# A change to a kernel

A Trainium2 kernel in Tile. Each change is traced through the code before it is run; then its result is given, and at the end why.

## The inputs

From the reference program:

~~~python
D_MODEL = 1024
BATCH = 1
SEQ = 256
DEPTH = 2
N_MIXERS = 2
N_MLSTM = (DEPTH + 1) // 2
N_HGRN = DEPTH // 2
CHUNK = 64
M_HEADS = 8
M_DV = D_MODEL // M_HEADS
M_DQK = M_DV // 2
M_QK = M_HEADS * M_DQK
M_V = M_HEADS * M_DV
M_PROJ = 2 * M_QK + 2 * M_V + 2 * M_HEADS
CONV_K = 4
IGATE_CAP = 15.0
HG_EXPAND = 128
HG_HEADS = D_MODEL // HG_EXPAND
HG_DK = HG_EXPAND
HG_DV = D_MODEL // HG_HEADS
HG_PROJ = 2 * HG_HEADS * HG_DK + 2 * D_MODEL
D_FF = 2816
N_EXPERTS = 8
TOP_K = 2
D_FF_EXPERT = D_FF // 2
EPS = 1e-6
NEG = -1e30
F_FLOOR = 1e-30
DEPTH_2 = 1
MEM_LEN = 256
MOBA_HEADS = 8
MOBA_HEAD_DIM = 64
MOBA_BLOCK = 256
MOBA_TOPK = 3
FOX_HEADS = 8
FOX_HEAD_DIM = 64
MEM_HEADS = 4
MEM_HEAD_DIM = 128
Q_BLOCK = 128
ROPE_THETA = 500000.0
ROPE_FRACTION_DIV = 4
N_BRANCHES = 3
D_FF_2 = ((-((-8 * D_MODEL) // 3)) + 255) // 256 * 256
NORM_EPS = 1e-6
MOBA_WIDTH = MOBA_HEADS * MOBA_HEAD_DIM
FOX_WIDTH = FOX_HEADS * FOX_HEAD_DIM
MEM_WIDTH = MEM_HEADS * MEM_HEAD_DIM
def setup_inputs(seed=0):
    out = dict(first_inputs(seed))
    for name, value in second_inputs(seed + 1).items():
        if name != "x":
            out[name + "_2"] = value
    return out
def setup_inputs(seed=0):
    import zlib
    import numpy as np
    out = dict(_drawn_inputs(seed))
    spreads = {}
    factors = {'norm1_w': 3.685,
     'norm2_w': 2.859,
     'm_i_bias': 8.0,
     'm_conv_b': 8.0,
     'm_norm_w': 6.537,
     'h_norm_w': 4.588,
     'g_q_moba_2': 4.199,
     'g_k_moba_2': 5.651,
     'g_q_fox_2': 4.697,
     'g_k_fox_2': 4.615,
     'g_q_mem_2': 8.0,
     'g_k_mem_2': 8.0,
     'g_mem_2': 5.847,
     'b_forget_2': 32.272}
    for name, (base, spread) in spreads.items():
        noise = np.random.default_rng([zlib.crc32(name.encode()), seed]).standard_normal(out[name].shape)
        drawn = base * np.exp(spread * noise) if base else spread * noise
        out[name] = jnp.asarray(drawn.astype(out[name].dtype))
    for name, factor in factors.items():
        out[name] = (out[name] * factor).astype(out[name].dtype)
    return out
~~~

## The kernel

This version passes the check below. Parts that the changes do not touch are left out, as marked.

~~~python
from collections import deque
from contextlib import ExitStack, contextmanager
from functools import partial
import numpy as np
import concourse.bacc as bacc
import concourse.bass as bass
import concourse.tile as tile
from concourse import mybir
from concourse.bass_utils import run_bass_kernel_spmd
F32 = mybir.dt.float32
F32R = mybir.dt.float32r
BF16 = mybir.dt.bfloat16
I32 = mybir.dt.int32
U32 = mybir.dt.uint32
AF = mybir.ActivationFunctionType
ALU = mybir.AluOpType
AX = mybir.AxisListType
P = 128
S = 256
D = 1024
DC = D // P
EPS = 1e-6
WHOLE = {0, 1, 2, 12}
FF = 2816
NE = 8
FFE = 1408
BIG = 1e30
TINY = 2.0 ** -60
def _cols(v):
    v = np.asarray(v).reshape(-1, P)
    return np.ascontiguousarray(v.T)
def _padcol(v):
    out = np.zeros((P, 1), np.float32)
    out[: v.shape[0], 0] = v
    return out
def _constants():
# ... lines 37 to 52 left out
    for n in range(7):
        L = 1 << n
# ... lines 55 to 76 left out
_CST, _CSTOFF = _constants()
def _vectors(i):
    parts = {
# ... lines 80 to 94 left out
        "gq_fox": _cols(np.tile(i["g_q_fox_2"][0], 2)),
        "gk_fox": _cols(np.tile(i["g_k_fox_2"][0], 2)),
# ... lines 97 to 106 left out
    return np.ascontiguousarray(np.concatenate(list(parts.values()), axis=1)), off
def _by_chunk(w):
    return np.ascontiguousarray(np.asarray(w).reshape(DC, P, -1).transpose(1, 0, 2).reshape(P, -1))
def _gate_weights(w):
    out = np.zeros((D, 40), np.float32)
    out[:, 0:8] = w[:, 3072:3080]
    out[:, 32:40] = w[:, 3080:3088]
    return _by_chunk(out)
def _transposed(x):
    return np.ascontiguousarray(np.asarray(x).reshape(S, DC, P).transpose(2, 1, 0).reshape(P, DC * S))
class Kernel:
    def __init__(self, ctx, tc, a, voff, out, tap=None):
# ... lines 119 to 121 left out
        pool = lambda name, **k: ctx.enter_context(tc.tile_pool(name=name, bufs=1, **k))
# ... lines 123 to 129 left out
        self.tiles, self.wide = 0, False
# ... lines 131 to 133 left out
    def t(self, pool, shape, tag, bufs=1, dt=F32):
        self.uid += 1
        return pool.tile(shape, dt, tag=tag, name=f"{tag}_{self.uid}", bufs=bufs)
    def bank(self, tag="ps"):
        return self.t(self.pp, [P, 512], tag, 4)
    def mm(self, out, l, r, start):
        self.last_mm = self.nc.tensor.matmul(out, l, r, start=start, stop=True, skip_group_check=True).ins
    def mm3(self, out, l, r, start):
        self.mm(out, l[0], r[0], start)
        if len(l) == 1:
            return
        self.mm(out, l[0], r[1], False)
        self.mm(out, l[1], r[0], False)
    def act(self, out, in_, f, **k):
        return self.nc.scalar.activation(out, in_, f, **k)
    def stt(self, out, in0, scalar, in1, op0, op1):
        return self.nc.vector.scalar_tensor_tensor(out, in0=in0, scalar=scalar, in1=in1, op0=op0, op1=op1)
    def tt(self, out, a, b, op):
        return self.nc.vector.tensor_tensor(out, a, b, op=op)
    def ts(self, out, a, s1, op0, s2=None, op1=None):
        if op1 is None:
            self.nc.vector.tensor_scalar(out, a, s1, None, op0=op0)
        else:
            self.nc.vector.tensor_scalar(out, a, s1, s2, op0=op0, op1=op1)
    def split(self, hi, lo, src):
        return self.act(hi, src, AF.Copy), self.tt(lo, src, hi.bitcast(F32), ALU.subtract)
    def raw(self, src, tag="raw"):
        t = self.t(self.wp, list(src.shape), tag, self.raws[tag])
        self.last_dma = self.nc.sync.dma_start(t, src).ins
        return t
    def tiles_t(self, w, c0, n=512, nk=DC):
        wv = w.rearrange("(k p) n -> p k n", p=P)
        return [wv[:, k0 : k0 + 4, c0 : c0 + n] for k0 in range(0, nk, 4)]
# ... lines 167 to 169 left out
        def ffn(wg, wu, wd, n):
            late = []
            for c0 in range(0, n, 512):
                m = min(512, n - c0)
                yield from t(wg, c0, m) + t(wu, c0, m) + late
                wv = wd.rearrange("(f p) n -> p f n", p=P)
                late = [wv[:, f : min(f + 2, (c0 + m) // P), :] for f in range(c0 // P, (c0 + m) // P, 2)]
            yield from late
        def columns(name, *starts):
            for c0 in starts:
                yield from t(a[name], c0)
# ... lines 181 to 195 left out
    def load(self):
        src = next(self.plan, None)
        if src is not None:
            self.tiles += 1
            self.loaded.append(self.raw(src, "raw2" if self.wide and self.tiles % 3 == 0 else "raw"))
        return src is not None
    def prepare(self, n):
        while len(self.ready) < n and (self.loaded or self.load()):
            self.ready.append(self.parts(self.loaded.popleft()))
    def weights(self, ahead=True):
        self.prepare(1)
        hl = self.ready.popleft()
        if ahead:
            self.prepare(self.depth)
        return hl
    @contextmanager
    def behind(self, *instructions):
        with ExitStack() as es:
            for ins in instructions:
                es.enter_context(self.tc.issue_after(ins))
            yield
    def parts(self, raw):
        self.taken += 1
        if self.taken - 1 in WHOLE:
            return (raw,)
        first = self.hold.pop() if self.hold else ()
        return self.parts_of(raw, first if isinstance(first, tuple) and first else (first, first))
    def parts_of(self, raw, behind):
        shape = list(raw.shape)
        hi = self.t(self.wp, shape, "whi", 3, F32R)
        lo = self.t(self.wp, shape, "wlo", 3, F32R)
        n = shape[1]
        step = max(1, n // 2)
        for k, first in zip(range(0, n, step), behind):
            with self.behind(*first):
                self.split(hi[:, k : k + step, :], lo[:, k : k + step, :], raw[:, k : k + step, :])
        return hi, lo
    def cst(self, name):
        g, o, n = _CSTOFF[name]
        return self.csts[g][:, o : o + n]
    def load_cst(self, pool, g):
        src = self.a[f"cst_{g}"]
        self.csts[g] = self.t(pool, list(src.shape), f"cst_{g}")
        self.nc.scalar.dma_start(self.csts[g], src)
    def vec(self, name, lo=0, n=None):
        o, w = self.voff[name]
        return self.vect[:, o + lo : o + lo + (n or w - lo)]
# ... lines 243 to 255 left out
    def like(self, hl, act, k):
        return [x[:, k, :] for x in act] if len(hl) == 2 else (self.full[:, k, :],)
    def proj_t(self, act, n=512, nk=DC, between=None, ends=None):
        nb = n // P
        banks = [self.bank("acc").rearrange("p (a s) -> p a s", a=2) for _ in range((nb + 1) // 2)]
# ... lines 261 to 263 left out
            def product(k, cb):
                return (
                    banks[cb // 2][:, cb % 2, :],
                    [x[:, k, cb * P : (cb + 1) * P] for x in hl],
                    self.like(hl, act, k0 + k),
                    k0 + k == 0 and cb % 2 == 0,
                )
# ... lines 271 to 280 left out
        return banks
    def proj_tok(self, act, between=None):
        banks = [self.bank("acc") for _ in range(2)]
        for k0 in (0, 4):
            hl = self.weights()
            for k in range(4):
                for tt in range(2):
                    self.mm3(
                        banks[tt],
                        [x[:, tt * P : (tt + 1) * P] for x in self.like(hl, act, k0 + k)],
                        [x[:, k, :] for x in hl],
                        k0 + k == 0,
                    )
                if between:
                    between(0.25)
        return banks
# ... lines 297 to 310 left out
    def mean_rsqrt(self, pool, sums, n, tag):
        v = self.t(pool, list(sums.shape), tag + "v", 2)
        self.ts(v, sums, 1.0 / n, ALU.mult, EPS, ALU.add)
        return self.rsqrt(pool, v, tag)
    def spread(self, out, col, start):
        self.mm(out, col.to_broadcast([P, P]), self.cst("ident"), start)
    def token_sums(self, out, sq, start, by=None):
        by = self.cst("ones")[:, 0:1] if by is None else by
        for tt in range(2):
            self.mm(out[:, tt, :], sq[:, tt * P : (tt + 1) * P], by, start and tt == 0)
    def stat_begin(self, tag="ps", second=None, together=6):
        self.second, self.together = second, together
        self.stbank = self.bank(tag)
        self.st = self.stbank[:, 0 : 2 if second is None else 4].rearrange("p (a b) -> p a b", a=2)
        self.stn = 0
    def stat_add(self, chunk, c=0):
        self.square(chunk, c)()
    def square(self, chunk, c=0):
        n, self.stn = self.stn, self.stn + 1
        together, by = (self.together, None) if self.second is None else (1, self.second[:, c, :])
        sq = self.t(self.tp, [P, S], "sq", 4)
        self.act(sq, chunk, AF.Square)
        if n < together:
            if n > 0:
                self.last_add = self.nc.gpsimd.tensor_tensor(sq, self.squares, sq, op=ALU.add).ins
            self.squares = sq
            if n < together - 1:
                return lambda: None
        return lambda: self.token_sums(self.st, sq, n == together - 1, by)
    def stat_end(self, busy=False):
        r = self.stat_tokens()
        if busy:
            self.idle_products(5)
        ps = self.stat_spread(r)
        if busy:
            with self.behind(self.last_mm):
                self.idle_products(3)
        return ps
    def idle_products(self, n):
        for _ in range(n):
            self.mm(self.stbank[:, S:], self.cst("ident"), self.x[:, 0, :], True)
    def stat_tokens(self):
        n = 1 if self.second is None else 2
        v = self.t(self.tp, [P, 2, n], f"st{n}v", 2)
        self.ts(v[:, :, 0], self.st[:, :, 0], 1.0 / D, ALU.mult, EPS, ALU.add)
        if n == 2:
            self.ts(v[:, :, 1], v[:, :, 0], EPS, ALU.mult)
            self.stt(v[:, :, 1], self.st[:, :, 1], 1.0 / D, v[:, :, 1], ALU.mult, ALU.add)
        return self.rsqrt(self.tp, v, f"st{n}")
    def stat_spread(self, r):
        n = r.shape[2]
        ps = self.bank()[:, : n * S].rearrange("p (a s) -> p a s", a=n)
        for i in reversed(range(n)):
            for tt in range(2):
                self.spread(ps[:, i, tt * P : (tt + 1) * P], r[:, tt, i : i + 1], i == n - 1 and tt == 0)
        return ps[:, 0, :] if n == 1 else ps
    def act_tiles(self):
        return [self.t(self.cp, [P, DC, S], "act_hi", 1, F32R), self.t(self.cp, [P, DC, S], "act_lo", 1, F32R)]
# ... lines 369 to 386 left out
    def scaled(self, x, g, tiles=None):
        hi, lo = tiles or self.act_tiles()
        for c in range(DC):
            self.act(hi[:, c, :], x[:, c, :], AF.Copy, scale=g[:, c : c + 1])
            last = self.stt(lo[:, c, :], x[:, c, :], g[:, c : c + 1], hi[:, c, :].bitcast(F32), ALU.mult, ALU.subtract)
        self.last_normed = [last.ins]
        self.hold = [] if tiles else [[last.ins]] * 3
        return hi, lo
    def held_factor(self, ps):
        r = self.t(self.rest, [P, S], "factor")
        self.act(r, ps, AF.Copy)
        return r
    def ada_tile(self, layer, j, tag="raw2"):
        w = self.t(self.wp, [P, 2, D], tag, self.raws[tag])
        self.nc.sync.dma_start(w, self.a["ada_w"][layer, 2 * j : 2 * j + 2].rearrange("c p k -> p c k"))
        o = layer * 48 + 2 * j
        with self.behind(*self.ada_behind):
            for i in range(2):
                last = self.nc.vector.scalar_tensor_tensor(
                    w[:, i, :], in0=w[:, i, :], scalar=1.0, in1=self.cond, op0=ALU.mult, op1=ALU.mult,
                    accum_out=self.mod[:, o + i : o + i + 1],
                )
            self.tt(self.mod[:, o : o + 2], self.mod[:, o : o + 2], self.vec("ada_b", o, 2), ALU.add)
        return last.ins
    def ada_until(self, n):
        while self.ada_now < n:
            self.ada_tile(self.ada_now // 24, self.ada_now % 24)
            self.ada_now += 1
    def ada_step(self, amount):
        self.ada_owed += amount
        while self.ada_owed >= 1:
            self.ada_owed -= 1
            self.ada_until(min(self.ada_now + 1, 48))
# ... lines 420 to 424 left out
        def normed(chunks):
            for c in chunks:
                t = self.t(self.tp, [P, S], "sq", 4)
                self.stt(t, x[:, c, :], g[:, c : c + 1], r, ALU.mult, ALU.mult)
                self.act(self.full[:, c, :], t, AF.Identity, bias=shift[:, c : c + 1])
        for j in range(4):
            self.ada_tile(0, j, "raw2" if j % 2 else "raw")
            last = self.ada_tile(0, 4 + j, "raw")
# ... lines 433 to 448 left out
    def mod_part(self, layer, i):
        o = layer * 48 + i * 8
        return self.mod[:, o : o + 8]
    def gain(self, layer, i, w):
        g = self.t(self.cp, [P, 8], f"gain{layer}{i}", 1)
        self.stt(g, self.mod_part(layer, i), 1.0, w, ALU.add, ALU.mult)
        return g
    def resid(self, ps, c, gate):
        chunk = self.x[:, c, :]
        if gate is None:
            resid = self.tt(chunk, ps, chunk, ALU.add)
        else:
            resid = self.stt(chunk, ps, gate[:, c : c + 1], chunk, ALU.mult, ALU.add)
        self.last_resid = resid.ins
        return self.square(chunk)
    def out_proj(self, act, gate, between=None, also=None):
        self.stat_begin()
        self.depth = 2
        def chunk(ps, c):
            sums = self.resid(ps, c, gate)
            def products():
                if also:
                    also(c)
                sums()
            return products
        for g in range(2):
            self.proj_t(act, between=between, ends=lambda banks, cb: chunk(banks[cb // 2][:, cb % 2, :], 4 * g + cb))
    def ffn(self, act, gate=None, between=None, factor=None):
# ... lines 477 to 484 left out
                def product(j, cb):
                    return (
                        down[0][cb // 2][:, cb % 2, :],
                        [x[:, j, cb * P : (cb + 1) * P] for x in hl],
                        hs[i + j],
                        first and i + j == 0 and cb % 2 == 0,
                    )
# ... lines 492 to 505 left out
        with self.tc.tile_pool(name="ffn", bufs=1) as pool:
# ... lines 507 to 549 left out
    def conditions(self, pool):
        self.cond = self.t(pool, [P, D], "cond")
        for half in range(2):
            ps = self.bank()
            for i in range(4):
                self.spread(ps[:, i * P : (i + 1) * P], self.vec("c", half * 4 + i, 1), i == 0)
            self.act(self.cond[:, half * 512 : (half + 1) * 512], ps, AF.Silu)
    def load_small(self, pool, name, plain=False):
        src = self.a[name]
        n = src.shape[1] // DC
        w = self.t(pool, [P, DC * n], name)
        self.nc.scalar.dma_start(w, src)
        if plain:
            return (w.rearrange("p (k n) -> p k n", k=DC),)
        hl = [self.t(pool, [P, DC, n], name + x, 1, F32R) for x in "hl"]
        with self.behind(*self.last_normed):
            self.split(*[x.rearrange("p k n -> p (k n)") for x in hl], w)
        return hl
    def small(self, out, hl, act):
        for k in range(DC):
            self.mm3(out, [x[:, k, :] for x in hl], self.like(hl, act, k), k == 0)
    def head_norm(self, pool, banks, heads, dst, scale, gain=None, by=None):
        nc = self.nc
        hd = 512 // heads
        ss = self.t(pool, [P, 2, heads], f"ss{heads}", 2)
        for tt in range(2):
            sq = self.t(self.tp, [P, 512], "sg", 2)
            square = self.act(sq, banks[tt], AF.Square, scale=1.0 if by is None else by[:, tt, :])
            total = nc.vector.tensor_reduce(ss[:, tt, :], sq.rearrange("p (h d) -> p h d", h=heads), axis=AX.X, op=ALU.add)
        self.last_squares = square.ins, total.ins
        r = self.mean_rsqrt(pool, ss, hd, f"r{heads}")
        if by is not None:
            self.tt(r, r, by.to_broadcast([P, 2, heads]), ALU.mult)
        for tt in range(2):
            y = self.t(self.tp, [P, 512], "h", 2)
            yv = y.rearrange("p (h d) -> p h d", h=heads)
            self.tt(yv, banks[tt].rearrange("p (h d) -> p h d", h=heads), r[:, tt, :].unsqueeze(2).to_broadcast([P, heads, hd]), ALU.mult)
            if gain is not None:
                self.tt(yv, yv, gain.unsqueeze(1).to_broadcast([P, heads, hd]), ALU.mult)
                tab = lambda n: self.cst(n)[:, tt * 8 : tt * 8 + 8].unsqueeze(1).to_broadcast([P, heads, 8])
                a, b, c, d = (self.t(pool, [P, heads, 8], n) for n in ("ra", "rb", "rc", "rd"))
                x1, x2 = yv[:, :, 0:8], yv[:, :, 8:16]
# ... lines 592 to 598 left out
            for c in range(4):
                nc.tensor.transpose(ps[:, c * P : (c + 1) * P], y[:, c * P : (c + 1) * P], self.cst("ident"))
            self.act(dst[:, :, tt * P : (tt + 1) * P], ps.rearrange("p (c t) -> p c t", c=4), AF.Copy, scale=scale)
    def run(self):
        nc, a, tc = self.nc, self.a, self.tc
# ... lines 604 to 606 left out
        with tc.tile_pool(name="cond", bufs=1) as pool:
# ... lines 608 to 612 left out
            with tc.tile_pool(name="mlstm", bufs=1) as mlstm:
# ... lines 614 to 630 left out
            with tc.tile_pool(name="hgrn", bufs=1) as hgrn:
                act = self.normed(x, self.stat_end(True), self.gain(1, 1, self.vec("n1", 8, 8)), self.mod_part(1, 0))
                act = self.hgrn(hgrn, act)
            self.ada_until(48)
        self.wide = False
        with tc.tile_pool(name="moe", bufs=1) as pool:
            kv = self.ctx.enter_context(tc.tile_pool(name="memkv", bufs=1, side="right"))
            self.mk = self.t(kv, [P, 4, S], "mk")
            self.mv = self.t(kv, [P, 2, 512], "mv")
            self.route_begin(pool)
            mem = self.memory_norm(pool)
            self.out_proj(act, self.mod_part(1, 2), also=self.route_add)
            self.tap("x3", x)
            self.moe(pool, mem)
        self.wide = False
        self.tap("x4", x)
        self.rest = self.ctx.enter_context(tc.tile_pool(name="rest", bufs=1, side="right"))
        g = self.t(self.rest, [P, 8], "gmix")
        self.tt(g, self.vec("final"), self.vec("g_mix"), ALU.mult)
        act = self.scaled(x, g)
        by = self.t(self.rest, [P, 2, 2], "by")
        nc.vector.tensor_copy(by, self.stat_tokens())
        self.attention(act, by)
        self.tap("x5", x)
        act = self.scaled(x, self.vec("g_ffn"))
        with self.behind(*self.last_normed):
            r = self.stat_tokens()
        down = self.ffn(act, factor=lambda: self.held_factor(self.stat_spread(r)))
        ov = self.out.rearrange("p (c s) -> p c s", c=DC)
        for b in range(4):
            self.tt(x[:, 2 * b : 2 * b + 2, :], down[b], x[:, 2 * b : 2 * b + 2, :], ALU.add)
            nc.sync.dma_start(ov[:, 2 * b : 2 * b + 2, :], x[:, 2 * b : 2 * b + 2, :])
    def memory_norm(self, pool):
        m = self.raw(self.a["memT"].rearrange("p (c s) -> p c s", c=DC))
        self.stat_begin()
        for c in range(DC):
            self.stat_add(m[:, c, :])
        tiles = [self.t(pool, [P, DC, S], n, 1, F32R) for n in ("yeh", "yel")]
        return self.scaled(m, self.vec("g_mem"), tiles), self.stat_tokens()
    def memory(self, pool, act, by):
        keys = self.proj_tok(act)
        products = self.last_mm
        self.head_norm(pool, keys, 4, self.mk, self.vec("gk_mem"), by=by)
        E = mybir.EngineType
        for engine, last in zip((E.PE, E.SP, E.Activation, E.DVE), (products, self.last_dma) + self.last_squares):
            with self.behind(last):
                self.tc.mark_branch_hint_location("overflow", "LikelyTaken", [engine])
        for tt, bank in enumerate(self.proj_tok(act)):
            self.act(self.mv[:, tt, :], bank, AF.Copy, scale=by[:, tt, :])
    def log_sigmoid(self, pool, f, tag):
        e = self.t(pool, [8, S], tag + "e")
        out = self.t(pool, [8, S], tag + "o")
        self.stt(e, f, -1.0, f, ALU.mult, ALU.max)
        self.act(e, e, AF.Exp, scale=-1.0)
        self.act(e, e, AF.Ln, bias=self.one[:8, 0:1])
        self.stt(out, f, 0.0, e, ALU.min, ALU.subtract)
        return out
    def two_rows(self, pool, rows, tag):
        both = self.t(pool, [P, S], tag, 1, F32R)
        self.nc.gpsimd.memset(both.bitcast(F32), 0.0)
        self.act(both[0:8, :], rows, AF.Copy)
        self.tt(both[32:40, :], rows, both[0:8, :].bitcast(F32), ALU.subtract)
        return both
    def row(self, out, both, h, start):
        self.mm(out, self.pick[:, h : h + 1].to_broadcast([P, P]), both, start)
    def running_sum(self, out, in_):
        n = in_.shape[0]
        self.nc.vector.tensor_tensor_scan(out, self.one[:n, :], in_, 0.0, op0=ALU.mult, op1=ALU.add)
    def mlstm(self, pool, act):
        nc, a = self.nc, self.a
        self.load_cst(pool, "mlstm")
        gate_w = self.load_small(pool, "gate_w", True)
        q = self.t(pool, [P, 4, S], "q")
        k = self.t(pool, [P, 4, S], "k")
        v = self.t(pool, [P, 2, D], "v")
        so = self.t(pool, [P, DC, S], "so")
        num = self.t(pool, [P, DC, S], "num")
        work = deque()
        def step(f):
            self.ada_step(f * 1.1)
            if work:
                work.popleft()()
        def convolved(g, dst):
            for b, bank in enumerate(self.proj_t(act, between=step if g else None)):
                for j in range(2):
                    cb = g * 4 + b * 2 + j
                    y = self.t(pool, [P, S], "conv", 2)
                    src = bank[:, j, :]
                    tap = lambda n: self.vec("conv_w", n * 8 + cb, 1)
                    self.act(y, src, AF.Identity, scale=tap(3), bias=self.vec("conv_b", cb, 1))
                    for n in range(3):
                        d = 3 - n
                        self.stt(y[:, d:], src[:, : S - d], tap(n), y[:, d:], ALU.mult, ALU.add)
                    self.act(dst[:, b * 2 + j, :], y, AF.Silu)
# ... lines 725 to 728 left out
        li, fp, bsum, u, mrun, floor = (row(n) for n in ("li", "fp", "bsum", "u", "mrun", "floor"))
        self.ts(li, gp[0:8, :S], self.vec("i_bias")[:8, :], ALU.add)
        nc.vector.tensor_copy(fp, gp[32:40, :S])
        self.ts(fp, fp, self.vec("f_bias")[:8, :], ALU.add)
        self.act(li, li, AF.Tanh, scale=1.0 / 15.0)
        lf = self.log_sigmoid(pool, fp, "lf")
        self.running_sum(bsum, lf)
        self.stt(u, li, 15.0, bsum, ALU.mult, ALU.subtract)
        nc.vector.tensor_tensor_scan(mrun, u, u, 0.0, op0=ALU.max, op1=ALU.max)
        self.tt(floor, bsum, mrun, ALU.add)
        self.act(floor, floor, AF.Exp, scale=-1.0)
        cols = self.t(pool, [P, 2, 2, 8], "cols")
        cps = self.bank()
        for n, src in enumerate((u, floor)):
            for sc in range(2):
                o = n * 16 + sc * 8
                nc.tensor.transpose(cps[:, o : o + 8], src[:, sc * P : (sc + 1) * P], self.cst("ident")[:8, :8])
        nc.vector.tensor_copy(cols.rearrange("p a b c -> p (a b c)"), cps[:, :32])
        low = self.cst("low")
        decay = []
        mrows = self.two_rows(pool, mrun, "mrows")
        def decay_of(h):
            pm = self.bank()
            self.row(pm[:, :S], mrows, h, True)
            e = self.t(pool, [P, 384], "e", 8)
            self.stt(e[:, 0:S], pm[:, :S], cols[:, 0, 0, h : h + 1], low, ALU.subtract, ALU.max)
            self.stt(e[:, S:384], pm[:, P:S], cols[:, 0, 1, h : h + 1], low[:, :P], ALU.subtract, ALU.max)
            self.act(e, e, AF.Exp, scale=-1.0)
            decay.append(e)
        work.extend(partial(decay_of, h) for h in range(8))
        convolved(1, k)
        probs = []
        def scores_of(c):
            pair = [(self.bank(), q[o : o + 64, c, :], k[o : o + 64, c, :]) for o in (0, 64)]
            for ps, qh, kh in pair:
                self.mm(ps[:, 0:S], kh[:, 0:P], qh, True)
            for ps, qh, kh in pair:
                self.mm(ps[:, S : S + P], kh[:, P:S], qh[:, P:S], False)
            for ps, qh, kh in pair:
                p = decay[len(probs)]
                self.stt(p, ps[:, :384], 0.125, p, ALU.mult, ALU.mult)
                probs.append(p)
        for c in range(4):
            work.extend(([lambda: None] * 3 if c == 0 else [lambda: None]) + [partial(scores_of, c)])
        for g in range(2):
            for tt, bank in enumerate(self.proj_tok(act, between=step)):
                self.act(v[:, tt, g * 512 : (g + 1) * 512], bank, AF.Copy)
        sums = self.bank()[:, :32].rearrange("p (n a h) -> p n a h", n=2, a=2)
        def values_of(h):
            p = probs[h]
            pn = self.bank()
            vh = v[:, :, h * P : (h + 1) * P]
            self.mm(pn[:, :S], vh[:, 0, :], p[:, :S], True)
            self.mm(pn[:, P:S], vh[:, 1, :], p[:, S:384], False)
            self.token_sums(sums[:, 0, :, h : h + 1], p[:, :S], h == 0)
            self.mm(sums[:, 0, 1, h : h + 1], p[:, S:384], self.cst("ones")[:, 0:1], False)
            sq = self.t(self.tp, [P, S], "sq", 4)
            self.act(sq, pn[:, :S], AF.Square)
            self.token_sums(sums[:, 1, :, h : h + 1], sq, False)
            self.last_num = self.act(num[:, h, :], pn[:, :S], AF.Copy, scale=self.vec("m_norm", h, 1)).ins
        work.extend(partial(values_of, h) for h in range(8))
        def gates(g):
            banks = self.proj_t(act, between=step)
            with self.tc.issue_after(self.last_num):
                for b, bank in enumerate(banks):
                    self.act(so[:, g * 4 + b * 2 : g * 4 + b * 2 + 2, :], bank, AF.Sigmoid)
# ... lines 795 to 815 left out
    def lower_bounds(self):
        self.lb, gam, inv, self.oml = (self.t(self.cp, [P, 8], n) for n in ("lb", "gam", "inv", "oml"))
        self.tt(gam, self.vec("lb"), self.vec("lb"), ALU.subtract)
        self.act(gam, gam, AF.Exp)
        self.nc.vector.reciprocal(inv, gam)
        self.tt(gam, gam, inv, ALU.mult)
        self.tt(self.lb, gam, gam, ALU.subtract)
        self.ts(self.oml, self.lb, -1.0, ALU.mult, 1.0, ALU.add)
    def hgrn(self, pool, act):
# ... lines 825 to 855 left out
        def queries(between=None):
            q = self.t(pool, [P, 4, S], "q", 2)
            for b, bank in enumerate(self.proj_t(act, between=between)):
                self.act(q[:, 2 * b : 2 * b + 2, :], bank, AF.Silu)
            return q
        def scores(q, k, bc, at, cr):
# ... lines 862 to 869 left out
            for n in range(8):
                L = 1 << n
# ... lines 872 to 928 left out
        def tiles():
            return self.t(pool, [P, 4, 2, P], "aT", 2), self.t(pool, [P, 4, P], "cross")
# ... lines 931 to 933 left out
        def step(amount):
            self.ada_step(amount)
            owed[0] += 2.25 * amount
            while owed[0] >= 1 and todo:
                owed[0] -= 1
                if next(todo[0], "end") == "end":
                    todo.popleft()
# ... lines 941 to 943 left out
        for g in range(2):
            for tt, bank in enumerate(self.proj_tok(act, between=step)):
                self.act(v[:, tt, g * 512 : (g + 1) * 512], bank, AF.Copy)
        hi, lo = self.act_tiles()
        y = outputs(0, *ac[0])
        for g in range(2):
            banks = self.proj_t(act, between=step)
            while todo:
                step(1)
            for b, bank in enumerate(banks):
                sl, to = slice(2 * b, 2 * b + 2), slice(4 * g + 2 * b, 4 * g + 2 * b + 2)
                sg = self.t(pool, [P, 2, S], "sgate", 2)
# ... lines 956 to 962 left out
    def route_begin(self, pool):
        nc = self.nc
        g, shift = self.gain(1, 4, self.vec("n2", 8, 8)), self.mod_part(1, 3)
        both = self.t(pool, [P, 4, 512], "late_w").rearrange("p a b -> p (a b)")
        self.gdiag = both[:, :D].rearrange("p (c n) -> p c n", c=DC)
        self.srow = both[:, D:]
        self.gw = self.t(self.cp, [P, DC, 8], "gw")
        nc.gpsimd.tensor_tensor(self.gw, self.router_w, g.unsqueeze(2).to_broadcast([P, DC, 8]), op=ALU.mult)
        for c in range(DC):
            nc.gpsimd.tensor_tensor(self.gdiag[:, c, :], self.cst("ident"), g[:, c : c + 1].to_broadcast([P, P]), op=ALU.mult)
        for half in range(2):
            ps = self.bank()
            for i in range(4):
                self.spread(ps[:, i * P : (i + 1) * P], shift[:, 4 * half + i : 4 * half + i + 1], i == 0)
            self.act(self.srow[:, half * 512 : half * 512 + 512], ps, AF.Copy)
        ps = self.bank()
        self.lgp = ps[:, :16].rearrange("p (a e) -> p a e", a=2)
        for c in range(DC):
            self.mm(ps[:, 16:24], shift[:, c : c + 1].to_broadcast([P, P]), self.router_w[:, c, :], c == 0)
        self.sw = self.t(self.cp, [P, 8], "sw")
        self.act(self.sw, ps[:, 16:24], AF.Copy)
    def route_add(self, c):
        for tt in range(2):
            self.mm(self.lgp[:, tt, :], self.x[:, c, tt * P : (tt + 1) * P], self.gw[:, c, :], False)
    def moe(self, pool, mem):
        nc, a, tc = self.nc, self.a, self.tc
        lg = self.t(pool, [P, 2, 8], "lg")
        xps = []
        for half in range(2):
            for tt in range(2):
                ps = self.bank("acc" if half else "ps")
                for c in range(4):
                    cc = half * 4 + c
# ... lines 996 to 998 left out
        for tt in range(2):
            self.stt(lg[:, tt, :], self.lgp[:, tt, :], r[:, tt, :], self.sw, ALU.mult, ALU.add)
        xt = [self.t(pool, [P, 2, D], n, 1, F32R) for n in ("xth", "xtl")]
        sm = lambda tag, shape=(P, 2, 8): self.t(pool, list(shape), tag)
        bcast = lambda x: x.unsqueeze(2).to_broadcast([P, 2, 8])
        desc = self.cst("desc").unsqueeze(1).to_broadcast([P, 2, 8])
        eq, oh1, oh2, l2 = (sm(n) for n in ("eq", "oh1", "oh2", "l2"))
        m1, m2, mx = (sm(n, (P, 2)) for n in ("m1", "m2", "mx"))
        def first_max(l, m, oh):
            nc.vector.tensor_reduce(m, l, axis=AX.X, op=ALU.max)
            self.tt(eq, l, bcast(m), ALU.is_ge)
            self.tt(eq, eq, desc, ALU.mult)
            nc.vector.tensor_reduce(mx, eq, axis=AX.X, op=ALU.max)
            self.tt(oh, eq, bcast(mx), ALU.is_equal)
        first_max(lg, m1, oh1)
        self.stt(l2, oh1, -3e38, lg, ALU.mult, ALU.add)
        first_max(l2, m2, oh2)
        mask, gate, pos, tmp = (sm(n) for n in ("mask", "gate", "pos", "tmp"))
        routed = self.tt(mask, oh1, oh2, ALU.add).ins
        pps = self.bank()
        self.mm(pps[:, 0:8], self.cst("before"), mask[:, 0, :], True)
        self.mm(pps[:, 8:16], self.cst("before"), mask[:, 1, :], False)
        self.mm(pps[:, 8:16], self.cst("ones"), mask[:, 0, :], False)
        self.mm(pps[:, 16:24], self.cst("ones"), mask[:, 0, :], False)
        self.mm(pps[:, 16:24], self.cst("ones"), mask[:, 1, :], False)
        nc.vector.tensor_copy(pos.rearrange("p a b -> p (a b)"), pps[:, :16])
        most = sm("most", (P, 1))
        mosti = self.t(pool, [P, 1], "mosti", 1, I32)
        nc.vector.tensor_reduce(most, pps[:, 16:24], axis=AX.X, op=ALU.max)
        nc.vector.tensor_copy(mosti, most)
        for n, ps in enumerate(xps):
            half, tt = n // 2, n % 2
            sl = slice(half * 512, half * 512 + 512)
            t = self.t(self.tp, [P, 512], "h", 2)
            self.stt(t, ps, r[:, tt, :], self.srow[:, sl], ALU.mult, ALU.add)
            self.split(xt[0][:, tt, sl], xt[1][:, tt, sl], t)
        e2, w1, w2 = (sm(n, (P, 2)) for n in ("e2", "w1", "w2"))
        self.tt(e2, m2, m1, ALU.subtract)
        self.act(e2, e2, AF.Exp)
        self.ts(w1, e2, 1.0, ALU.add)
        nc.vector.reciprocal(w1, w1)
        self.tt(w2, w1, e2, ALU.mult)
        self.tt(gate, oh1, bcast(w1), ALU.mult)
        self.tt(tmp, oh2, bcast(w2), ALU.mult)
        self.tt(gate, gate, tmp, ALU.add)
        self.wide = True
        self.hold = [[routed], []]
        self.memory(pool, *mem)
        self.depth = 1
        while len(self.loaded) < 2:
            self.load()
        over = nc.values_load(mosti[0:1, 0:1], min_val=0, max_val=S)
        self.hold = []
        with tc.If(over > P, label="overflow"):
            late = self.t(pool, [P, 2, 8], "late")
            self.ts(late, pos, float(P), ALU.subtract)
            self.experts(pool, xt, late, mask, gate, True)
        self.experts(pool, xt, pos, mask, gate, False)
    def experts(self, pool, xt, pos, mask, gate, late):
        nc, a = self.nc, self.a
        g2 = self.mod_part(1, 5)
        def load(src):
            if not late:
                return self.weights()
            w = self.t(pool, [P, 4, 512], "late_w")
            w = w.rearrange("p a b -> p (a b)")[:, : src.shape[1] * src.shape[2]].rearrange("p (a b) -> p a b", a=src.shape[1])
            nc.sync.dma_start(w, src)
            return (w,)
        def product(out, x, w, start):
            if not late:
                self.mm3(out, x, w, start)
            else:
                self.mm(out, x[0].bitcast(F32), w[0], start)
                self.mm(out, x[1].bitcast(F32), w[0], False)
        for pr in range(NE // 2):
            disp = self.t(pool, [P, 2, 2, P], "disp", 2, F32R)
            for i in range(2):
                e = 2 * pr + i
                for tt in range(2):
                    self.ts(disp[:, tt, i, :], self.cst("iota"), pos[:, tt, e : e + 1], ALU.is_equal, mask[:, tt, e : e + 1], ALU.mult)
            xe = self.act_tiles()
            for c in range(DC):
                ps = self.bank()
                for n in range(2):
                    for tt in range(2):
                        self.mm(ps[:, n * S : (n + 1) * S], xt[n][:, tt, c * P : (c + 1) * P], disp[:, tt, :, :].rearrange("p e s -> p (e s)"), n + tt == 0)
                self.act(xe[0][:, c, :], ps[:, :S], AF.Copy)
                self.act(xe[1][:, c, :], ps[:, S:], AF.Copy)
            gps = self.bank()
            gslot = self.t(pool, [P, 2], "gslot", 2)
            for i in range(2):
                e = 2 * pr + i
                for tt in range(2):
                    self.mm(gps[:, i : i + 1], disp[:, tt, i, :].bitcast(F32), gate[:, tt, e : e + 1], i + tt == 0)
            nc.vector.tensor_copy(gslot, gps[:, :2])
            back = self.t(pool, [P, 2, S], "back", 1, F32R)
            bps = self.bank()
            for i in range(2):
                for tt in range(2):
                    self.mm(bps[:, i * S + tt * P : i * S + (tt + 1) * P], disp[:, tt, i, :], self.identr, i + tt == 0)
            self.act(back.rearrange("p a s -> p (a s)"), bps, AF.Copy)
            ye = [self.t(pool, [P, 2, D], n, 1, F32R) for n in ("yeh", "yel")]
            for i in range(2):
                e = 2 * pr + i
                wg = a["moe_w_gate"][e].rearrange("(k p) n -> p k n", p=P)
                wu = a["moe_w_up"][e].rearrange("(k p) n -> p k n", p=P)
                wd = a["moe_w_down"][e].rearrange("(f p) n -> p f n", p=P)
                yb = []
                def turned(h, n):
                    hps = self.bank()
                    for f in range(n // P):
                        nc.tensor.transpose(hps[:, f * P : (f + 1) * P], h[:, f * P : (f + 1) * P], self.cst("ident"))
                    ht = [self.t(pool, [P, 512], m, 2, F32R) for m in ("hth", "htl")]
                    self.split(ht[0][:, :n], ht[1][:, :n], hps[:, :n])
                    return ht
                def down(ht, c0, n):
                    nf = n // P
                    if not yb:
                        yb.extend([self.bank(), self.bank()])
                    for f0 in range(0, nf, 2):
                        m = min(2, nf - f0)
                        fc = c0 // P + f0
                        hl = load(wd[:, fc : fc + m, :])
                        for f in range(m):
                            sl = slice((f0 + f) * P, (f0 + f + 1) * P)
                            for half in range(2):
                                product(yb[half], [x[:, sl] for x in ht], [x[:, f, half * 512 : half * 512 + 512] for x in hl], fc + f == 0)
                pend = None
                for c0 in range(0, FFE, 512):
                    n = min(512, FFE - c0)
                    bk = []
                    for wv in (wg, wu):
                        ps = self.bank("acc")
                        for k0 in (0, 4):
                            hl = load(wv[:, k0 : k0 + 4, c0 : c0 + n])
                            for k in range(4):
                                product(ps[:, :n], [x[:, k0 + k, i * P : (i + 1) * P] for x in xe], [x[:, k, :] for x in hl], k0 + k == 0)
                        bk.append(ps)
                        if wv is wg and pend is not None:
                            pend = (turned(pend[0], pend[2]),) + pend[1:]
                    sg = self.t(self.tp, [P, 512], "sg", 2)
                    h = self.t(self.tp, [P, 512], "h", 2)
                    self.act(sg[:, :n], bk[0][:, :n], AF.Silu)
                    self.tt(h[:, :n], sg[:, :n], bk[1][:, :n], ALU.mult)
                    if c0 + n == FFE:
                        h = turned(h, n)
                    if pend is not None:
                        down(*pend)
                    pend = (h, c0, n)
                down(*pend)
                for half in range(2):
                    hs = slice(half * 512, half * 512 + 512)
                    self.act(ye[0][:, i, hs], yb[half], AF.Copy, scale=gslot[:, i : i + 1])
                    self.stt(ye[1][:, i, hs], yb[half], gslot[:, i : i + 1], ye[0][:, i, hs].bitcast(F32), ALU.mult, ALU.subtract)
            last = not late and pr == NE // 2 - 1
            if last:
                second = self.t(self.cp, [P, DC, 2], "second")
                nc.vector.tensor_copy(second[:, :, 0], self.one[:, :DC])
                self.tt(second[:, :, 1], self.vec("final"), self.vec("final"), ALU.mult)
                self.stat_begin("acc", second)
            for c2 in range(4):
                ps = self.bank()
                for j in range(2):
                    c = 2 * c2 + j
                    for i in range(2):
                        for n in range(2):
                            self.mm(ps[:, j * S : (j + 1) * S], ye[n][:, i, c * P : (c + 1) * P], back[:, i, :], i + n + j == 0)
                    self.stt(self.x[:, c, :], ps[:, j * S : (j + 1) * S], g2[:, c : c + 1], self.x[:, c, :], ALU.mult, ALU.add)
                    if last:
                        self.stat_add(self.x[:, c, :], c)
    def causal_heads(self, pool, q, k, v, y, bias):
        nc = self.nc
        queries = (slice(0, P), slice(P, 384))
        for c in range(4):
# ... lines 1173 to 1175 left out
            for ps, qh, kh in pair:
                self.mm(ps[:, P:384], qh[:, P:S], kh, False)
            if bias is not None:
                for i, (ps, qh, kh) in enumerate(pair):
                    self.row(ps[:, 0:P], bias[:, 0:P], 2 * c + i, False)
                    self.row(ps[:, P:384], bias, 2 * c + i, False)
            for ps, qh, kh in pair:
                self.mm(ps[:, 0:P], self.identb, self.upb, False)
                self.mm(ps[:, S:384], self.identb, self.upb, False)
            probs = []
            for ps, qh, kh in pair:
                nm, sm = (self.t(pool, [P, 2], n, 2) for n in ("nm", "sm"))
                e = self.t(pool, [P, 384], "e", 2)
                for j, sl in enumerate(queries):
                    nc.vector.tensor_reduce(nm[:, j : j + 1], ps[:, sl], axis=AX.X, op=ALU.max, negate=True)
                    last = self.act(e[:, sl], ps[:, sl], AF.Exp, bias=nm[:, j : j + 1], accum_out=sm[:, j : j + 1])
                nc.vector.reciprocal(sm, sm)
                for j, sl in enumerate(queries):
                    self.ts(e[:, sl], e[:, sl], sm[:, j : j + 1], ALU.mult)
                pt = self.bank()
                for j in range(3):
                    nc.tensor.transpose(pt[:, j * P : (j + 1) * P], e[:, j * P : (j + 1) * P], self.cst("ident"))
                p = self.t(pool, [P, 384], "p", 2)
                nc.vector.tensor_copy(p, pt[:, :384])
                probs.append(p)
            po = self.bank()
            heads = [(po[i * 64 : i * 64 + 64], v[:, :, (2 * c + i) * 64 : (2 * c + i + 1) * 64], p) for i, p in enumerate(probs)]
            for out, vh, p in heads:
                self.mm(out[:, :S], vh[:, 0, :], p[:, :S], True)
            for out, vh, p in heads:
                self.mm(out[:, P:S], vh[:, 1, :], p[:, S:384], False)
            self.split(y[0][:, c, :], y[1][:, c, :], po[:, :S])
        return last
    def attention(self, act, both):
        nc, a = self.nc, self.a
        with ExitStack() as es:
            pool = es.enter_context(self.tc.tile_pool(name="attn", bufs=1))
            self.load_cst(pool, "attn")
            self.identb = self.t(pool, [P, P], "identb", 1, BF16)
            nc.vector.tensor_copy(self.identb, self.cst("ident"))
            self.upb = self.t(pool, [P, P], "upb", 1, BF16)
            nc.vector.tensor_copy(self.upb, self.cst("up"))
            merged = self.t(pool, [P, DC, S], "merged")
            flat = lambda x: x.rearrange("p a s -> p (a s)")
            by = both[:, :, 1:2]
            def qk(heads, tag, scale, gain=None, banks=None):
                out = self.t(pool, [P, 4, S], tag, 2)
                self.head_norm(pool, banks or self.proj_tok(act), heads, out, scale, gain, by)
                return out
            def scaled(gain, scale):
                g = self.t(pool, [P, 1], "scaled" + gain)
                self.ts(g, self.vec(gain), scale, ALU.mult)
                return g
            def values():
                v = self.t(self.wp, [P, 2, 512], "raw2", self.raws["raw2"])
                for tt, bank in enumerate(self.proj_tok(act)):
                    self.act(v[:, tt, :], bank, AF.Copy, scale=by[:, tt, :])
                return v
            def gates(last):
                sa = self.t(pool, [P, DC, S], "sa")
                for g in range(2):
                    for b, bank in enumerate(self.proj_t(act)):
                        c = g * 4 + 2 * b
                        self.tt(sa[:, c : c + 2, :], bank, r.unsqueeze(1).to_broadcast([P, 2, S]), ALU.mult)
                with self.tc.issue_after(last.ins):
                    for c in range(0, DC, 2):
                        self.act(sa[:, c : c + 2, :], sa[:, c : c + 2, :], AF.Sigmoid)
                return sa
# ... lines 1244 to 1257 left out
            def outputs():
                return [self.t(pool, [P, 4, S], n, 1, F32R) for n in ("yh", "yl")]
# ... lines 1260 to 1314 left out
_WEIGHTS = (
# ... lines 1316 to 1319 left out
def arrays_of(inputs):
    i = {k: np.asarray(v) for k, v in inputs.items()}
    vecs, voff = _vectors(i)
    arrays = {"vecs": vecs, "xT": _transposed(i["x"][0]), "memT": _transposed(i["mem_2"][0])}
    arrays["gate_w"] = _gate_weights(i["m_w_in"][0])
    arrays["router_w"] = _by_chunk(i["moe_router"][0])
    arrays["forget_w"] = _by_chunk(i["w_in_2"][0][:, 3072:3080])
    arrays.update(_CST)
    arrays["ada_w"] = np.ascontiguousarray(i["ada_w"].transpose(0, 2, 1).reshape(2, 6 * DC, P, D))
    for n in _WEIGHTS:
        arrays[n] = np.ascontiguousarray(i[n][0])
    return arrays, voff
def kernel(**inputs):
    arrays, voff = arrays_of(inputs)
    nc = bacc.Bacc("TRN2", target_bir_lowering=False, num_devices=1)
    aps = {}
    for n, v in arrays.items():
        aps[n] = nc.dram_tensor(f"in_{n}_dram", v.shape, mybir.dt.from_np(v.dtype), kind="ExternalInput").ap()
    out = nc.dram_tensor("out_0_dram", (P, DC * S), F32, kind="ExternalOutput").ap()
    with tile.TileContext(nc) as tc, ExitStack() as ctx:
        Kernel(ctx, tc, aps, voff, out).run()
    r = run_bass_kernel_spmd(nc, [{f"in_{n}_dram": v for n, v in arrays.items()}], core_ids=[0])
    o = np.asarray(r.results[0]["out_0_dram"]).reshape(P, DC, S)
    return np.ascontiguousarray(o.transpose(2, 1, 0).reshape(1, S, D))
~~~

## The check

Each version is built for the chip and then run in the instruction-level simulator with its race detector on. The run must end, and the outputs must be finite and agree with the reference within bounds. A version can fail by a data race, a semaphore race, a deadlock, NaN or inf, wrong values, a read of memory that it has not written, or a refusal by the build. The simulator fills memory that was never written with NaN and refuses most reads of bytes that still belong to an earlier tile. Tile gives a tile its slot at its first write; tiles of one tag take their slots in the order in which the code first writes them, while other ready work may be reordered; a deadlock over slots is found when the kernel is built.

## Change 1, to the kernel above

~~~diff
--- before.py
+++ after.py
@@ -675,8 +675,11 @@
         for engine, last in zip((E.PE, E.SP, E.Activation, E.DVE), (products, self.last_dma) + self.last_squares):
             with self.behind(last):
                 self.tc.mark_branch_hint_location("overflow", "LikelyTaken", [engine])
-        for tt, bank in enumerate(self.proj_tok(act)):
-            self.act(self.mv[:, tt, :], bank, AF.Copy, scale=by[:, tt, :])
+        banks = self.proj_tok(act)
+        def values():
+            for tt, bank in enumerate(banks):
+                self.act(self.mv[:, tt, :], bank, AF.Copy, scale=by[:, tt, :])
+        return values
     def log_sigmoid(self, pool, f, tag):
         e = self.t(pool, [8, S], tag + "e")
         out = self.t(pool, [8, S], tag + "o")
@@ -1043,7 +1046,8 @@
         self.tt(gate, gate, tmp, ALU.add)
         self.wide = True
         self.hold = [[routed], []]
-        self.memory(pool, *mem)
+        disp = self.dispatch(pool, pos, mask, 0)
+        values = self.memory(pool, *mem)
         self.depth = 1
         while len(self.loaded) < 2:
             self.load()
@@ -1053,8 +1057,16 @@
             late = self.t(pool, [P, 2, 8], "late")
             self.ts(late, pos, float(P), ALU.subtract)
             self.experts(pool, xt, late, mask, gate, True)
-        self.experts(pool, xt, pos, mask, gate, False)
-    def experts(self, pool, xt, pos, mask, gate, late):
+        values()
+        self.experts(pool, xt, pos, mask, gate, False, disp)
+    def dispatch(self, pool, pos, mask, pr):
+        disp = self.t(pool, [P, 2, 2, P], "disp", 2, F32R)
+        for i in range(2):
+            e = 2 * pr + i
+            for tt in range(2):
+                self.ts(disp[:, tt, i, :], self.cst("iota"), pos[:, tt, e : e + 1], ALU.is_equal, mask[:, tt, e : e + 1], ALU.mult)
+        return disp
+    def experts(self, pool, xt, pos, mask, gate, late, disp=None):
         nc, a = self.nc, self.a
         g2 = self.mod_part(1, 5)
         def load(src):
@@ -1071,11 +1083,8 @@
                 self.mm(out, x[0].bitcast(F32), w[0], start)
                 self.mm(out, x[1].bitcast(F32), w[0], False)
         for pr in range(NE // 2):
-            disp = self.t(pool, [P, 2, 2, P], "disp", 2, F32R)
-            for i in range(2):
-                e = 2 * pr + i
-                for tt in range(2):
-                    self.ts(disp[:, tt, i, :], self.cst("iota"), pos[:, tt, e : e + 1], ALU.is_equal, mask[:, tt, e : e + 1], ALU.mult)
+            if pr or disp is None:
+                disp = self.dispatch(pool, pos, mask, pr)
             xe = self.act_tiles()
             for c in range(DC):
                 ps = self.bank()
~~~

### Trace

**Step 1. The hunks in order.**
- `memory`: the two ACT copies into `self.mv` move into a closure `values`, which is returned. `banks = self.proj_tok(act)` stays in place. Touched: two "acc" PSUM banks, `by`, `self.mv`.
- `moe`: `disp = self.dispatch(pool, pos, mask, 0)` comes before `self.memory`, whose result is kept as `values`.
- `moe`: after the `tc.If` block, `values()` runs, then `experts(..., False, disp)`.
- New method `dispatch`: the four `self.ts` calls that fill a "disp" tile (2 slots, `[P, 2, 2, P]`, F32R).
- `experts`: new parameter `disp=None`; the inline build becomes `if pr or disp is None:`.

**Step 2. Are the two value banks still written and readable?**
`proj_tok` allocates `banks = [self.bank("acc") for _ in range(2)]` and accumulates over `k0` 0 and 4. It returns a list with all products already issued. The old `enumerate(self.proj_tok(act))` also finished the call before the first copy, so the matmul order is unchanged. The copies read `bank` [128, 512] in fp32 from PSUM on ScalarE and write `self.mv[:, tt, :]` in SBUF. Engine, memories and dtypes are as before. Only the position moves, from before the branch to after it.

**Step 3. Do the banks survive the branch, given that the late path also takes "acc" banks?**
The tag has 4 slots. In code order `memory` takes keys0, keys1, values0, values1. The keys banks are last read in `head_norm` by the `self.tt(yv, banks[tt]...)` multiply, which comes before the branch, so those two slots become free. values0 and values1 are counted as held, because in code order their reader is after the `If`.

By hand for the late path, pr 0, i 0:
- c0=0: the gate bank takes one free slot, the up bank the other. `self.act(sg...)` reads the first and `self.tt(h...)` the second.
- c0=512: gate and up take the two slots again after those reads.
- c0=1024, n=384: the same.
- Last trip, pr 3, i 1, c0=1024: still two live at a time.

`stat_begin("acc", second)` is guarded by `last = not late and ...`, so no third "acc" bank is taken inside the branch. The need is 2, and 2 are free.

**Step 4. Does that count depend on slots being given from a free set, and not in strict rotation?**
In strict rotation the third late "acc" tile would need the slot of values0, whose reader lies after the block in the code, and the build could deadlock unless that reader is reordered ahead of the block. The passing code settles this. In `mlstm`, `sums = self.bank()` is a "ps" tile that every `values_of(h)` for h=0..7 writes, while each call also takes `pn = self.bank()`. That is eight further tiles on four slots with one held throughout. Under rotation the fifth `pn` would wait for `sums`, which is not finished until h=7. That code builds, so a held slot is skipped, and the late path's two slots suffice.

**Step 5. Could a late matmul disturb the held partial sums?**
The Trainium skill's page on PSUM says that a first matmul clears the written bits of its whole 2 KiB bank, over the quadrants it writes. Each `bank` is `[P, 512]` in fp32, exactly one bank. The late products therefore clear bits only in their own banks. The value banks are complete anyway, and ScalarE reads the data, which the clearing leaves alone. Nothing here touches values0 or values1.

**Step 6. Is `disp` still intact when the normal pass reads it?**
The tag has 2 slots and the early tile holds one. In the late call `disp` is None:
- pr=0: `disp is None` is true, so a tile goes into the other slot.
- pr=1: `pr` is true; the tile waits for pr 0's last reader, the `bps` matmuls with `disp[:, tt, i, :]`, which stand earlier in the code.
- pr=3: the same again.

One slot serves them in turn, with less overlap but no cycle, since no reader of pr's tile depends on the tile of pr+1. In the normal call pr=0 keeps the passed tile and pr=1..3 build new ones over two slots.

**Step 7. Are the operands of `dispatch` ready, and are they the right ones?**
It reads `pos`, `mask` and `self.cst("iota")`. `mask` is written by `routed = self.tt(mask, oh1, oh2, ALU.add)`, and `pos` by the `tensor_copy` from `pps[:, :16]`; both stand above the new call. Neither is changed later: the late path writes `late` by `self.ts(late, pos, float(P), ALU.subtract)`. The early tile therefore holds the normal positions, and the late pass builds its own from `late`. The lines that load the group with "iota" are left out. `desc` and `before` are read through the same accessor earlier in `moe`; whether they share a group with "iota" is not visible. The old late path read "iota" only a little further on, and no printed line in between loads a constant group.

**Step 8. Does `by` live long enough?**
`by` is `self.stat_tokens()` from `memory_norm`, in `self.tp`. `rsqrt`, which fixes its tag and slots, is left out. Between the old and new copies lie only `load`, `values_load` and the late experts; none of them calls `stat_tokens`, `rsqrt` or `head_norm`. No new tile of its tag is thus written while it waits. The reverse direction, a later tile waiting on `by`, first arises after the normal experts, when `values()` has run.

**Step 9. Are the "yeh"/"yel" tiles a hazard?**
`memory_norm` keeps its activations under those tags with one slot, and late `ye` reuses them. The closure reads only `banks` and `by`; the readers of `act` are the matmuls of `proj_tok`, still ahead of the branch. The slots are released where they were.

**Step 10. Order on the engines.**
On DVE four `tensor_scalar` operations now precede the memory work. `self.hold = [[routed], []]` only queues splits behind `routed`, an earlier DVE instruction, so no loop forms. On ACT two copies leave the stretch before the branch. The hints still follow `products`, `last_dma` and `last_squares`, all set before them.

**Step 11. Is `self.mv` written on both paths before its use?**
`values()` stands outside the `with tc.If`, so it runs taken or not. The `memkv` pool lives on `self.ctx`, and attention, the later reader, starts after `moe`. Names also resolve: `values` closes over `banks` and `by`, and no nested function in `experts` uses `disp`.

**Step 12. Weighing.**
No place led to a fault. The riskiest new access is the read of two "acc" banks after a conditional block that itself needs "acc" banks. It is closed by the two-bank need of `ps = self.bank("acc")` per `c0`, together with the guard `last = not late and ...`. The forecast is that the version builds and agrees with the reference; the remaining doubt is how the builder carries held slots across the branch.

Verdict before the run: it passes the check (chance of passing: 87 in 100).

### Result

The version deadlocked.

~~~text
DeadlockException: Deadlock detected!
Tile disp_726_5649 (needed by I-5646, BassTileConditionalBlock from kernel.py::1056) is waiting for a slot of tag 'disp' of pool 'moe' (bufs=2); only 1 of that tag's slots is held (by disp_692_5441), but this control-flow block can't start until as many are free as its body uses.
Tile raw_1186_8196 (needed by I-8197, InstDMACopy from kernel.py::162) is waiting for a slot of tag 'raw' of pool 'weights' (bufs=4); all of that tag's slots are held by raw_1160_8075, raw_1169_8120, raw_1176_8150, raw_724_5630.
Tile whi_1158_8057 (needed by I-8059, InstActivation from kernel.py::148) is waiting for a slot of tag 'whi' of pool 'weights' (bufs=3); all of that tag's slots are held by whi_1155_8038, whi_718_5566, whi_721_5598.
Tile raw2_1193_8237 (needed by I-8238, InstDMACopy from kernel.py::162) is waiting for a slot of tag 'raw2' of pool 'weights' (bufs=2); all of that tag's slots are held by raw2_1166_8100, raw2_1179_8170.
If the tiles on a line above must be live at the same time, raise bufs= for their tag or give some of them another tag.
  line 1348, in kernel: with tile.TileContext(nc) as tc, ExitStack() as ctx:
~~~

## Trying a fix

The message says that the conditional block cannot start until "disp" has as many free slots as its body uses; bufs=2, and disp_692_5441 holds one. The change's early `dispatch` call writes that tile, read only after the block. The body builds four "disp" tiles, so it uses both slots. The waits for raw, whi and raw2 are likely knock-on. The same slip is likely on "acc": `values` keeps two of four banks while the body takes six per expert. Both tags must stay out of the body. The late `disp` fits "sg" exactly, 2 KiB per partition, and is read out before the first `sg`. Late gate and up banks can come from "ps"; a fifth "acc" bank cannot exist, since "ps" and "acc" fill all eight.

~~~diff
--- before.py
+++ after.py
@@ -1060,6 +1060,6 @@
         values()
         self.experts(pool, xt, pos, mask, gate, False, disp)
-    def dispatch(self, pool, pos, mask, pr):
-        disp = self.t(pool, [P, 2, 2, P], "disp", 2, F32R)
+    def dispatch(self, pool, pos, mask, pr, tag="disp"):
+        disp = self.t(pool, [P, 2, 2, P], tag, 2, F32R)
         for i in range(2):
             e = 2 * pr + i
@@ -1085,5 +1085,5 @@
         for pr in range(NE // 2):
             if pr or disp is None:
-                disp = self.dispatch(pool, pos, mask, pr)
+                disp = self.dispatch(self.tp if late else pool, pos, mask, pr, "sg" if late else "disp")
             xe = self.act_tiles()
             for c in range(DC):
@@ -1138,5 +1138,5 @@
                     bk = []
                     for wv in (wg, wu):
-                        ps = self.bank("acc")
+                        ps = self.bank("ps" if late else "acc")
                         for k0 in (0, 4):
                             hl = load(wv[:, k0 : k0 + 4, c0 : c0 + n])
~~~

The body no longer takes "disp" or "acc", so tiles held over the branch cannot stop it. The new risk is the count on "ps": at c0=1024 two `yb` banks, the gate bank and `hps` make four, and `hps` is read out before the up bank is written, so four suffice. No slot is added. The remaining doubts are the F32R tile under "sg" and some other held tag that the first message hid. Chance of passing: 83 in 100.

The patched version passed the check.

The pass confirms that the "disp" wait is gone, though not on a chip; the "acc" hunk was not run alone. "Both tags must stay out of the body" is too strong: the early tile could take its own tag, and a body limited to two "acc" banks would also fit the rule. The patch cures the fault for the check and keeps both moves. The late path now takes these tiles from "ps" and "sg".

## Why change 1 failed

The rule that decides comes from the message: a control-flow block needs, before its start, as many free slots of a tag as its body uses. Here that closes a loop. The block waits for the early "disp" tile to be released, that tile's readers are in the normal `self.experts(pool, xt, pos, mask, gate, False, disp)`, and they cannot be reordered ahead of the block: they write "ps" tiles, a tag that the body also takes, and tiles of one tag take their slots in the order in which the code first writes them.

The kernel before the change built "disp" only inside `experts` and copied the value banks before the branch, so neither was held there.

On a chip. The build stops while the instructions are being ordered, so no program exists and nothing reaches a chip.

The trace in hindsight. Step 6 went wrong: "One slot serves them in turn, with less overlap but no cycle". It treated the late body as straight-line code whose tiles take slots one after another, but the body starts as a unit. Given the message's rule, the printed `2, F32R` in the "disp" allocation, the late call without `disp`, and the reader after `tc.If` point to the clash.

Step 3 made the same assumption for "acc": "The need is 2, and 2 are free" counts live tiles at one moment, not what the block reserves. By the message's rule the need is likely all four, though no run tested that alone.

Step 4's evidence from `mlstm` bears only on a held slot in code outside a block; it says nothing about a block's start, so its close, "the late path's two slots suffice", does not follow. Step 12 called the "acc" read the riskiest access and named the builder's handling of held slots as its doubt, yet closed the first with that count and never turned the doubt on "disp". The patched version takes both tags out of the late body.

To carry over. When a change keeps a tile that the body does not use live across a control-flow block such as `tc.If`, add for its tag the slots held at the block's start by tiles that the body does not use and all the slots the body uses; the sum must not exceed `bufs`. Do not count only the body's peak of live tiles.
